# A change to a kernel

A Trainium2 kernel in raw Bass. Each change is traced through the code before it is run; then its result is given, and at the end why.

## The inputs

From the reference program:

~~~python
D_MODEL = 1024
BATCH = 1
SEQ = 512
DEPTH = 1
N_META = 16
EPS = 1e-6
POOL_WINDOWS = (2, 4, 8, 16)
N_POOL_GROUPS = 4
D_POOL = D_MODEL // 2
POOL_GROUP = D_POOL // N_POOL_GROUPS
N_HEADS = 8
D_LAT = D_MODEL // 8
N_IDX_HEADS = 8
D_IDX = 32
INDEX_SCALE = (N_IDX_HEADS ** -0.5) * (D_IDX ** -0.5)
ATTN_SCALE = D_LAT ** -0.5
Q_BLOCK = 128
TOP_K_MAX = 256
D_CONV = D_MODEL // 2
CONV_WIDTH = 3
N_BRANCH = 3
D_FF = -(-8 * D_MODEL // (3 * 256)) * 256
SPLITS = (D_POOL, N_HEADS * D_LAT, D_LAT, N_IDX_HEADS * D_IDX, D_IDX,
          N_IDX_HEADS, D_CONV, D_CONV, D_CONV, N_BRANCH * D_MODEL)
N_IN = sum(SPLITS)
PLE_DIM = 256
HEAD_DIM = 64
FOX_HEADS = 8
SB_HEADS = 8
FOX_WIDTH = FOX_HEADS * HEAD_DIM
SB_WIDTH = SB_HEADS * HEAD_DIM
D_FF_2 = 2816
FORGET_BIAS_INIT = 2.0
IN_SIZES = (FOX_WIDTH, FOX_WIDTH, FOX_WIDTH, FOX_HEADS, SB_WIDTH, SB_WIDTH, SB_WIDTH, D_MODEL, D_MODEL)
IN_WIDTH = 3 * FOX_WIDTH + FOX_HEADS + 3 * SB_WIDTH + 2 * D_MODEL
def setup_inputs(seed=0):
    out = dict(first_inputs(seed))
    for name, value in second_inputs(seed + 1).items():
        if name != "x":
            out[name + "_2"] = value
    return out
def setup_inputs(seed=0):
    import zlib
    import numpy as np
    out = dict(_drawn_inputs(seed))
    spreads = {}
    factors = {'b_gate': 8.0,
     'kv_norm_g': 3.856,
     'ffn1_norm_2': 2.801,
     'forget_bias_2': 45.992,
     'q_norm_2': 8.0,
     'k_norm_2': 8.0,
     'ffn2_norm_2': 3.363,
     'ple_norm_2': 54.576}
    for name, (base, spread) in spreads.items():
        noise = np.random.default_rng([zlib.crc32(name.encode()), seed]).standard_normal(out[name].shape)
        drawn = base * np.exp(spread * noise) if base else spread * noise
        out[name] = __import__('jax').numpy.asarray(drawn.astype(out[name].dtype))
    for name, factor in factors.items():
        out[name] = (out[name] * factor).astype(out[name].dtype)
    return out
~~~

## The kernel

This version passes the check below. Parts that the changes do not touch are left out, as marked.

~~~python
from contextlib import ExitStack
import concourse.bass as bass
from concourse import mybir
F32 = mybir.dt.float32
F32R = mybir.dt.float32r
ACT = mybir.ActivationFunctionType
ALU = mybir.AluOpType
AX = mybir.AxisListType
P = 128
D = 1024
DK = D // P
T = 512
META = 16
TM = T + META
HALF = TM // 2
ROW = 576
QB = T // P
CH = 2048
CW = CH // DK
EPS = 1e-6
HEADS = 8
D_LAT = 128
ATTN_SCALE = D_LAT ** -0.5
D_IDX = 32
# ... lines 25 to 28 left out
HEAD_DIM = 64
DOWN_K = (8, 8, 6)
NEG = -1.0e30
UNITS = 4
Z_TOP = 60.0
TAKEN = -3.0e38
O_U, O_Q, O_C, O_QI, O_KI, O_CB, O_CC, O_CU, O_G = 0, 512, 1536, 1664, 1920, 1960, 2472, 2984, 3496
KW = D_IDX + HEADS
S_FQ, S_FK, S_FV, S_FL, S_SQ, S_SK, S_SV, S_GF, S_GS = 0, 512, 1024, 1536, 1544, 2056, 2568, 3080, 4104
# ... lines 38 to 40 left out
C_FQ, C_FK, C_FL, C_FV, C_SQ, C_SK, C_SV, C_GF, C_GS, C_MX, C_O2 = 106, 108, 110, 111, 113, 115, 117, 119, 123, 127, 131
C_PG, C_PP, N_CHUNKS = 169, 173, 174
V_N1, V_N2, V_FIN, V_F1, V_MX, V_F2, V_PL, V_BG, V_PS, V_CW, V_KV, V_QN, V_KN, V_ROWS, V_FP = (
    0, 8, 16, 24, 32, 40, 48, 56, 80, 84, 96, 97, 98, 99, 99)
SB_STEPS, _n = [], 0
# ... lines 46 to 50 left out
SCORES = [(q, h, k0, min(k0 + w, META + P * (q + 1)))
# ... lines 52 to 59 left out
def build(nc, I, out):
    with ExitStack() as ctx:
        def sb(name, shape, dt=F32):
            return ctx.enter_context(nc.sbuf_tensor(name, shape, dt))
        def sem(name):
            return ctx.enter_context(nc.semaphore(name))
# ... lines 66 to 71 left out
        raw = sb("raw", [P, 2, CH])
        whi = sb("whi", [P, 2, CH], F32R)
        wlo = sb("wlo", [P, 2, CH], F32R)
# ... lines 75 to 79 left out
        ident = sb("ident", [P, P])
        identr = sb("identr", [P, P], F32R)
        ones = sb("ones", [P, P])
        causalr = sb("causalr", [P, P], F32R)
        strictr = sb("strictr", [P, P], F32R)
# ... lines 85 to 144 left out
        qF = at("qF", 0, [P, 4, T])
        kF = at("kF", 2048, [P, 4, T])
        qS = at("qS", 4096, [P, 4, T])
        kS = at("kS", 6144, [P, 4, T])
        yfh = at("yfh", 0, [P, 4, T], F32R)
        yfl = at("yfl", 2048, [P, 4, T], F32R)
        ysh = at("ysh", 4096, [P, 4, T], F32R)
        ysl = at("ysl", 6144, [P, 4, T], F32R)
        vF = at("vF", 8192, [P, QB, HEADS, P], F32R)
        qt1 = [at(f"qt1{z}", 12288 + 2048 * z, [P, T], F32R) for z in range(2)]
        qt2 = [at(f"qt2{z}", 12800 + 2048 * z, [P, T], F32R) for z in range(2)]
        kt1 = [at(f"kt1{z}", 13312 + 2048 * z, [P, T], F32R) for z in range(2)]
        kt2 = [at(f"kt2{z}", 13824 + 2048 * z, [P, T], F32R) for z in range(2)]
        vS = at("vS", 16384, [P, QB, T])
# ... lines 159 to 161 left out
        fpT = [at("fpT0", 18432, [P, QB, T]), at("fpT1", 20480, [P, QB, T])]
        rtq = at("rtq", 22528, [P, 4, T])
        pu = at("pu", 22528, [P, UNITS, T])
        sel = at("sel", 24576, [P, HEADS, P])
# ... lines 166 to 169 left out
        sq1 = [at(f"sq1{z}", 25600 + 1536 * z, [P, T], F32R) for z in range(2)]
        sk1 = [at("sk10", 26112, [P, T], F32R), nc.alloc_sbuf_tensor_at("sk11", [P, T], F32R, offset=first_start)]
        sk2 = [at("sk20", 26624, [P, T], F32R), nc.alloc_sbuf_tensor_at("sk21", [P, T], F32R, offset=ssum_start)]
# ... lines 173 to 175 left out
        m2l = at("m2l", 20480, [P, DK, T], F32R)
        sg = at("sg", 0, [P, DK, T])
        pTh = at("pTh", 4096, [P, 2, T], F32R)
        pTl = at("pTl", 5120, [P, 2, T], F32R)
        ptT = at("ptT", 7168, [P, 2, T])
        ps = ctx.enter_context(nc.psum_tensor("ps", [P, 8, 512], F32))
        raw_in = [sem("raw_in0"), sem("raw_in1")]
# ... lines 183 to 188 stand in the diff
        x_in = [sem(f"x_in{n}") for n in range(DK)]
        lat_in, lat_hi, lat_lo = [sem("lat_in0"), sem("lat_in1")], sem("lat_hi"), sem("lat_lo")
        vec_in, misc_in = sem("vec_in"), sem("misc_in")
        hq_ln = sem("hq_ln")
        sq_done, ssum_done, xh_done, x_split = sem("sq_done"), sem("ssum_done"), sem("xh_done"), sem("x_split")
        ss_done, rt_done, rs_done = sem("ss_done"), sem("rt_done"), sem("rs_done")
        dve_seq = sem("dve_seq")
        act_seq = sem("act_seq")
        ks_hi, ks_lo, qi_hi, qst_hi, qst_lo, wi_turned, wi_done = (
            sem("ks_hi"), sem("ks_lo"), sem("qi_hi"), sem("qst_hi"), sem("qst_lo"), sem("wi_turned"), sem("wi_done"))
        sc_zero = sem("sc_zero")
        s_ready, relu_done, score_acc = sem("s_ready"), sem("relu_done"), sem("score_acc")
        csq_done, css_done, crt_done, c_done, c_turned, ctok_done = (
            sem("csq_done"), sem("css_done"), sem("crt_done"), sem("c_done"), sem("c_turned"), sem("ctok_done"))
        pooled_done, mix_done, ah_done, a_split = sem("pooled_done"), sem("mix_done"), sem("ah_done"), sem("a_split")
        co_done, coh_done, co_split = sem("co_done"), sem("coh_done"), sem("co_split")
        sig_done, mul_done, m_done, mh_done, m_split = (
            sem("sig_done"), sem("mul_done"), sem("m_done"), sem("mh_done"), sem("m_split"))
        silu_done, h_done, h_hi, h_split = sem("silu_done"), sem("h_done"), sem("h_hi"), sem("h_split")
        xn_done, gain_done = sem("xn_done"), sem("gain_done")
# ... lines 209 to 215 stand in the diff
            sem("fz_done"), sem("ft_done"), sem("f_done"), sem("f_hi"), sem("f_rows"), sem("f_lo"))
        v_hi, st_zero = sem("v_hi"), sem("st_zero")
        z_capped, sp_done = sem("z_capped"), sem("sp_done")
        p_in, ph_done, p_split = sem("p_in"), sem("ph_done"), sem("p_split")
        o_done, o_out = sem("o_done"), sem("o_out")
        def bank(c, t):
            return 2 * t if isinstance(c, int) and (C_GB <= c < C_WB or C_SQ <= c < C_MX) else 4 * (c % 2) + 2 * t
        def n_cols(c):
# ... lines 224 to 227 left out
            for d in C_D:
                if d <= c < d + 12 and (c - d) % 3 == 2:
                    return DOWN_K[2] * CW
            return CH
        def raw_level(c, per, i):
            return lin(32 * (c // 2 + c % 2), 16 * per, i)
        def score_bank(n):
            return 2 * (n % 4) + 1
        def turn_bank(n):
# ... lines 237 to 246 stand in the diff
        w1 = I["w_in"][0].rearrange(kin, p=P)
        w2 = I["w_in_2"][0].rearrange(kin, p=P)
        block = ctx.enter_context(nc.Block())
        @block.sync
        def _(sp):
            def slot(c, k, w):
                return raw[:, c % 2, 0:k * w].rearrange("p (k n) -> p k n", k=k)
            def load(c, parts, per=0, i=None):
                if c >= 2:
                    sp.wait_ge(w_lo, lin(c - 1, per, i))
                    sp.sem_inc(raw_taken, 1)
                for dst, src in parts:
                    sp.dma_start(dst, src).then_inc(raw_in[c % 2], 16)
            def square(c, w, at_col, per=0, i=None):
                s = slot(c, DK, CW)
                sel = slice(at_col, at_col + CW) if isinstance(at_col, int) else bass.ds(sp.snap(at_col), CW)
                load(c, [(s[:, 0:4], w[:, 0:4, sel]), (s[:, 4:8], w[:, 4:8, sel])], per, i)
            def two(c, wa, wb, at_col, per, i):
                s = slot(c, DK, CW)
                sel = bass.ds(sp.snap(at_col), CW)
                load(c, [(s[:, 0:4], wa[:, :, sel]), (s[:, 4:8], wb[:, :, sel])], per, i)
            def ffn(f, gate, up, down):
                with sp.Fori(0, FK // 2) as i:
                    for j in range(2):
                        c = C_F[f] + j
                        s = slot(c, DK, CW)
                        sel = bass.ds(sp.snap(i * CW + P * j), P)
                        load(c, [(s[:, :, 0:P], gate[:, :, sel]), (s[:, :, P:CW], up[:, :, sel])], 2, i)
                with sp.Fori(0, 2) as i:
                    for j in range(2):
                        sel = bass.ds(sp.snap(i * (2 * CW) + j * CW), CW)
                        for r, kn in enumerate(DOWN_K):
                            c = C_D[f] + 3 * j + r
                            s = slot(c, kn, CW)
                            k0, hk = sum(DOWN_K[:r]), kn // 2
                            load(c, [(s[:, 0:hk], down[:, k0:k0 + hk, sel]),
                                     (s[:, hk:kn], down[:, k0 + hk:k0 + kn, sel])], 6, i)
            half = DK // 2 * (P + KW)
# ... lines 285 to 295 left out
            with sp.Fori(0, 2) as i:
                for q in range(2):
                    c = C_AC + 3 * q
                    square(c, w1, i * (2 * CW) + (O_G + CW * q), 6, i)
                    square(c + 1, w1, i * (2 * CW) + (O_G + 2 * D + CW * q), 6, i)
                    two(c + 2, wa, wc, i * (2 * CW) + CW * q, 6, i)
            wb = I["w_b"][0].rearrange(kin, p=P)
            for j in range(4):
                square(C_GB + j, w1, O_G + D + CW * j)
            with sp.Fori(0, 2) as i:
                for q in range(2):
                    square(C_WB + q, wb, i * (2 * CW) + CW * q, 2, i)
            wo = I["w_o"][0].rearrange(kin, p=P)
            with sp.Fori(0, 2) as i:
                for j in range(2):
                    square(C_O + j, wo, i * (2 * CW) + CW * j, 2, i)
            gu = I["w_gate_up"][0].rearrange(kin, p=P)
            ffn(0, gu[:, :, 0:D_FF], gu[:, :, D_FF:2 * D_FF], I["w_down"][0].rearrange(kin, p=P))
            ffn(1, I["ffn1_w_gate_2"][0].rearrange(kin, p=P), I["ffn1_w_up_2"][0].rearrange(kin, p=P),
                I["ffn1_w_down_2"][0].rearrange(kin, p=P))
            for c0, o in ((C_FQ, S_FQ), (C_FK, S_FK)):
                for j in range(2):
# ... lines 318 to 326 stand in the diff
                for q in range(2):
                    two(C_MX + q, wf, ws, i * (2 * CW) + CW * q, 2, i)
            wo2 = I["w_out_2"][0].rearrange(kin, p=P)
            with sp.Fori(0, 2) as i:
                for j in range(2):
                    square(C_O2 + j, wo2, i * (2 * CW) + CW * j, 2, i)
# ... lines 333 to 335 left out
            for j in range(4):
                square(C_PG + j, wg, CW * j)
                if j == 1:
                    sp.wait_ge(tile_done, 2 * C_PG)
                    sp.dma_start(ptT[:], I["p"].rearrange("(k p) t -> p k t", p=P)).then_inc(p_in, 16)
# ... lines 341 to 343 left out
            for n in range(DK):
                sp.wait_ge(o_done, n + 1)
# ... lines 346 to 348 left out
        def _(pool):
# ... lines 350 to 361 left out
            def low(c, per=0, i=None):
                n = n_cols(c) // 4
                pool.wait_ge(w_hi, lin(c + 1, per, i))
                for part in range(4):
                    cs = slice(n * part, n * part + n)
                    ins = pool.tensor_tensor(wlo[:, c % 2, cs], raw[:, c % 2, cs], whi[:, c % 2, cs].bitcast(F32), ALU.subtract)
                ins.then_inc(w_lo, 1)
# ... lines 369 to 374 left out
            half = DK // 2 * (P + KW)
            pool.wait_ge(lat_hi, 1)
            pool.tensor_tensor(wlo[:, 0, 0:half], raw[:, 0, 0:half], whi[:, 0, 0:half].bitcast(F32), ALU.subtract).then_inc(lat_lo, 1)
            pool.wait_ge(w_hi, C_LAT + 1)
            pool.tensor_tensor(wlo[:, 0, half:2 * half], raw[:, 0, half:2 * half], whi[:, 0, half:2 * half].bitcast(F32),
                               ALU.subtract).then_inc(w_lo, 1)
            low(C_QI)
# ... lines 382 to 387 left out
            pool.memset(sel[:], 0.0).then_inc(consts, 1)
            for z in range(2):
                pool.wait_ge(consts, 10 + z)
                pool.memset(kt2[z][far(z), :].bitcast(F32), 0.0).then_inc(consts, 1)
            for z, first in enumerate((0, 32, 64, 96)):
                pool.wait_ge(consts, 12 + z)
                pool.affine_select(out=sel[:], in_=sel[:], compare_op=ALU.not_equal, fill=1.0, base=-first,
                                   pattern=[[-1, HEADS], [0, P]], channel_multiplier=1).then_inc(consts, 1)
# ... lines 396 to 412 stand in the diff
            pool.wait_ge(st_zero, 2)
            def fox_pair(i):
# ... lines 415 to 440 stand in the diff
            low(C_PP)
        @block.tensor
        def _(pe):
            def passes(o, s, w_of, xhi, xlo, first, last):
                pe.matmul(o, w_of(whi), xhi, start=first, stop=False)
                pe.matmul(o, w_of(whi), xlo, start=False, stop=False)
                return pe.matmul(o, w_of(wlo), xhi, start=False, stop=last)
# ... lines 448 to 450 left out
            def chunk(c, hi, lo, per=0, i=None, X=None, full=(False, False), widths=(P, P), between=None, steps=None, ready=None):
# ... lines 452 to 454 left out
                else:
                    pe.wait_ge(w_lo, lin(c + 1, per, i))
                for t in range(2):
# ... lines 458 to 462 left out
                    for k in range(DK):
# ... lines 464 to 470 left out
                        if full[t]:
                            for z in range(2):
                                cs = slice(HALF * z, HALF * z + HALF)
                                mm = passes(ps[0:m, b + z, 0:HALF], s, w_of, hi[:, k, cs], lo[:, k, cs], k == 0, k == DK - 1)
                        else:
                            cs = slice(0, T) if hi.shape[2] == T else slice(META, TM)
                            mm = passes(ps[0:m, b, :], s, w_of, hi[:, k, cs], lo[:, k, cs], k == 0, k == DK - 1)
# ... lines 478 to 483 left out
            THIRDS = (2, 5, DK - 1)
            def norm_sums(S, c):
                pe.wait_ge(ssum_done, 9 * (S + 1))
                if S == 0:
                    for z in range(2):
                        mm = pe.matmul(ps[:, 5 + 2 * z, 0:HALF], ones[:], ssum[:, HALF * z:HALF * z + HALF], start=True, stop=True)
                else:
                    mm = pe.matmul(ps[:, bank(c + 1, 0) + 1, :], ones[:], ssum[:, META:TM], start=True, stop=True)
                if S == 2:
                    pe.wait_ge(ssum2_done, 9)
                    mm = pe.matmul(ps[:, bank(c + 1, 1) + 1, :], ones[:], ssum2, start=True, stop=True)
                mm.then_inc(ss_done, 1)
            def pair(c, hi_a, lo_a, hi_b, lo_b, per, i):
                s = c % 2
                pe.wait_ge(w_lo, lin(c + 1, per, i))
                for t in range(2):
                    pe.wait_ge(acc_free, lin(2 * (c - 2) + t + 1, 2 * per, i))
                    for z, (h, l) in enumerate(((hi_a, lo_a), (hi_b, lo_b))):
                        for k in range(4):
                            o = CW * (4 * z + k) + P * t
                            mm = passes(ps[:, bank(c, t) + z, :], s, lambda wt: wt[:, s, o:o + P],
# ... lines 505 to 589 left out
            def attention(A, read, scores, key_tiles, value_piece, bank_left, extra=0):
                def qk(n):
                    if n >= 2:
                        pe.wait_ge(A[read], n - 1)
                    scores(n).then_inc(A["lg_ready"], 1)
                def step(n):
                    if n + 2 < QB * HEADS:
                        qk(n + 2)
                    h, q = divmod(n, QB)
                    if 1 <= n <= QB * HEADS:
                        pe.wait_ge(A["pt_copy_a"], n)
                        if extra:
                            pe.wait_ge(A["pt_copy_d"], n)
                    if h >= 1:
                        if q == 0:
                            bank_left(h - 1)
                        value_piece(h - 1, q).then_inc(A["pv_ready"], 1)
                    if n < QB * HEADS:
                        pe.wait_ge(A["p_ready"], n + 1)
                        key_tiles(n, q).then_inc(A["pt_ready"], 1)
                return qk, step
            A = att["dsa"]
# ... lines 612 to 662 left out
            for q in range(QB):
                mm = pe.transpose(ps[:, 1, P * q:P * q + P], rs[:, META + P * q:META + P * q + P], ident[:])
# ... lines 665 to 671 left out
            def tokens(c, steps=None):
                s = c % 2
                pe.wait_ge(w_lo, c + 1)
                for t in range(2):
                    pe.wait_ge(acc_free, 2 * (c - (1 if c >= C_SQ else 2)) + t + 1)
                    for z in range(2):
                        q = 2 * t + z
                        o = ps[:, bank(c, t), CW * z:CW * z + CW]
                        for k in range(DK):
# ... lines 681 to 684 left out
                            mm = pe.matmul(o, tl, ch, start=False, stop=k == DK - 1)
                            if z and k == DK - 1:
                                mm.then_inc(tile_done, 1)
                            if steps and (z, k) in ((0, 4), (1, 2), (1, DK - 1)):
                                steps(t, THIRDS[((0, 4), (1, 2), (1, DK - 1)).index((z, k))])
            pe.wait_ge(w_lo, C_FL + 1)
            pe.wait_ge(acc_free, 2 * (C_FL - 2) + 1)
            for k in range(DK):
                mm = passes(ps[0:HEADS, bank(C_FL, 0), :], 0, lambda wt: wt[:, C_FL % 2, HEADS * k:HEADS * k + HEADS],
                            xh[:, k, META:TM], xl[:, k, META:TM], k == 0, k == DK - 1)
            mm.then_inc(tile_done, 2)
            head_sums(6)
            head_sums(7)
            tokens(C_FV)
            tokens(C_FV + 1)
            F = att["fox"]
            def row(h):
                return HEAD_DIM * (h % 2)
            def fox_scores(n):
                h, q = divmod(n, QB)
# ... lines 705 to 711 stand in the diff
                return pe.matmul(ps[:, b, P * q:w], identr[:], causalr[:], start=False, stop=True, skip_group_check=True)
            def fox_qk(n):
                if n >= 2:
                    pe.wait_ge(F["exp_done"], n - 1)
                fox_scores(n).then_inc(F["lg_ready"], 1)
            def fox_piece(h, j):
                o = ps[:, out_bank(h), P * j:T]
                if j == 0:
                    pe.wait_ge(F["pt_copy_a"], QB * (h + 1))
                    pe.wait_ge(F["pt_copy_d"], QB * (h + 1))
                    if h >= 2:
                        pe.wait_ge(F["y_sum"], h - 1)
                pe.matmul(o, vF[:, j, h, :], fpTh[:, j, P * j:T], start=j == 0, stop=False)
                pe.matmul(o, vF[:, j, h, :], fpTl[:, j, P * j:T], start=False, stop=j == QB - 1).then_inc(F["pv_ready"], 1)
            def fox_step(n):
                h, q = divmod(n, QB)
                if n + 2 < QB * HEADS:
                    fox_qk(n + 2)
                if n < QB * HEADS:
                    if n >= 2:
                        pe.wait_ge(F["pt_copy_a"], n - 1)
                        pe.wait_ge(F["pt_copy_d"], n - 1)
                    pe.wait_ge(F["p_ready"], n + 1)
                    for j in range(q + 1):
                        mm = pe.transpose(ps[:, turn_bank(n), P * j:P * j + P], pu[:, n % UNITS, P * j:P * j + P], ident[:])
# ... lines 737 to 757 stand in the diff
            fox_qk(0)
            fox_qk(1)
            for j in range(6):
# ... lines 761 to 794 stand in the diff
                for q in range(2):
                    pair(C_MX + q, yfh, yfl, ysh, ysl, 2, i)
            with pe.Fori(0, 2) as i:
                for j in range(2):
                    chunk(C_O2 + j, m2h, m2l, 2, i, ready=DK)
            ffn(2, 4, 4)
            chunk(C_PG, xh, xl, X=5, between=lambda: norm_sums(5, C_PG))
# ... lines 802 to 805 left out
            pe.wait_ge(w_lo, C_PP + 1)
            pe.wait_ge(acc_free, 2 * C_PP)
            for n in range(DK):
                if n >= 4:
                    pe.wait_ge(acc_free, 2 * C_PP + n - 3)
                for k in range(2):
                    o = D * k + P * n
                    mm = passes(ps[:, 2 * (n % 4) + 1, :], 0, lambda wt: wt[:, C_PP % 2, o:o + P],
# ... lines 814 to 816 left out
        def _(act):
# ... lines 818 to 832 left out
            def square(n, per=0, i=None, lo=META):
                act.activation(sq[:, lo:TM], one(hT, lin(n, per, i))[:, lo:TM], ACT.Square).then_inc(sq_done, 1)
# ... lines 835 to 964 left out
            def copy_turned(A, n, bank_no, turned, heads_kept):
                h, q = divmod(n, QB)
                act.wait_ge(A["pt_ready"], n + 1)
                if heads_kept == 2 and h >= 2:
                    act.wait_ge(A["pv_ready"], QB * (h - 1))
                if heads_kept == 1 and h >= 1:
                    act.wait_ge(A["pv_ready"], n - QB + 1)
                act.activation(turned[:, 0:q + 1, P * q:P * q + P],
                               ps[:, bank_no, 0:P * (q + 1)].rearrange("p (j t) -> p j t", j=q + 1),
                               ACT.Copy).then_inc(A["pt_copy_a"], 1)
            A = att["dsa"]
# ... lines 976 to 1043 left out
            act.activation(fFs[:], fF[:], ACT.Copy).then_inc(f_hi, 1)
            act.wait_ge(consts, 16)
            for z in range(2):
                act.activation(kt2[z][far(z).start:far(z).start + HEADS, :], fF[:], ACT.Copy).then_inc(f_rows, 1)
            def values_high(c, j):
                for t in range(2):
                    act.wait_ge(tile_done, 2 * c + t + 1)
                    for z in range(2):
                        q = 2 * t + z
                        ins = act.activation(vF[:, q, 4 * j:4 * j + 4, 0:HEAD_DIM],
# ... lines 1054 to 1086 stand in the diff
                    act.wait_ge(F["pt_ready"], n - UNITS + 1)
                act.wait_ge(F["lg_ready"], n + 1)
                probabilities(F, n, ps[:, 2 * (n % 2) + 1, 0:w], pu[:, n % UNITS, 0:w])
            def pair_high(A, hi, n):
                if n % (2 * QB) == QB - 1 and n >= QB:
                    h = n // QB - 1
                    act.wait_ge(A["pv_ready"], QB * (h + 1))
                    act.activation(hi[:, h // 2, :], ps[:, 7, :], ACT.Copy).then_inc(A["hi_done"], 1)
            def fox_pair(i):
                act.wait_ge(F["y_sum"], 2 * i + 2)
                act.activation(yfh[:, i, :], ysum, ACT.Copy).then_inc(F["hi_done"], 1)
            def fox_step(n):
                h, q = divmod(n, QB)
                if n < QB * HEADS:
                    copy_turned(F, n, turn_bank(n), fpTh, 1)
                if n + 2 < QB * HEADS:
                    fox_unit(n + 2)
                if n % (2 * QB) == QB and n > QB:
                    fox_pair(n // (2 * QB) - 1)
                if q == QB - 1 and h >= 1:
                    act.wait_ge(F["pv_ready"], QB * h)
                    if h >= 2:
# ... lines 1109 to 1129 stand in the diff
                act.activation(t, t, ACT.Exp).then_inc(act_seq, 1)
                act.wait_ge(act_seq, 3 + n)
                act.activation(t, t, ACT.Ln, bias=ones[:, 0:1]).then_inc(sp_done, 1)
            def sb_unit(n):
                t = pu[:, n % UNITS, 0:P * (n % QB + 1)]
                act.wait_ge(B["lg_read"], n + 1)
                act.activation(t, t, ACT.Exp).then_inc(B["p_ready"], 1)
# ... lines 1137 to 1152 stand in the diff
                        sb_step(n)
                    if third < 3:
                        high_part(C_GF + j + 1, third)
            high(C_MX + 1)
            act.preload_act_table_set("sigmoid_and_others")
            act.wait_ge(acc_free, 2 * C_MX)
            with act.Fori(0, 2) as i:
# ... lines 1160 to 1182 left out
        def _(dve):
            steps = [0]
            def link(ins):
                ins.then_inc(dve_seq, 1)
                steps[0] += 1
                dve.wait_ge(dve_seq, steps[0])
# ... lines 1189 to 1434 left out
                dve.tensor_scalar(probs, probs, rden[:, n:n + 1], None, ALU.mult).then_inc(A["p_ready"], 1)
            A = att["dsa"]
# ... lines 1437 to 1537 left out
            def values_low(c, j):
                for t in range(2):
                    dve.wait_ge(v_hi, 2 * j + t + 1)
                    for z in range(2):
                        q = 2 * t + z
                        hs = slice(4 * j, 4 * j + 4)
                        ins = stt(vF[:, q, hs, HEAD_DIM:P], ps[:, bank(c, t), CW * z:CW * z + CW].rearrange("p (h d) -> p h d", h=4),
# ... lines 1545 to 1565 left out
                dve.tensor_tensor(ysum[near(h), :], ps[0:HEAD_DIM, out_bank(h), :], yhalf[0:HEAD_DIM, :], ALU.add).then_inc(F["y_sum"], 1)
            def pair_low(A, hi_part, lo_part, n):
                if n % (2 * QB) == QB - 1 and n >= QB:
                    h = n // QB - 1
                    dve.wait_ge(A["hi_done"], h // 2 + 1)
                    dve.tensor_tensor(lo_part[:, h // 2, :], ps[:, 7, :], hi_part[:, h // 2, :].bitcast(F32),
                                      ALU.subtract).then_inc(A["y_split"], 1)
            def fox_step(n):
                if n + 2 < QB * HEADS:
                    fox_least(n + 2)
                if n < QB * HEADS:
                    fox_low(n)
                if n + 2 < QB * HEADS:
                    fox_share(n + 2)
                if n % QB == QB - 1 and n >= QB:
                    fox_sum(n // QB - 1)
            def sb_projection(c, t):
                if c < C_SK:
                    done(c, t)
                    stt(qS[:, 2 * (c - C_SQ) + t, :], ps[:, bank(c, t), :], HEAD_DIM ** -0.5, rsx,
                        ALU.mult, ALU.mult).then_inc(acc_free, 1)
                elif c < C_SV:
# ... lines 1588 to 1593 stand in the diff
            for j in range(6):
                for third in range(6):
# ... lines 1596 to 1625 stand in the diff
                        scaled(gates[:, 2 * j + third // 3, :], C_GF + j, third // 3)
                    for n in SB_STEPS[6 * j + third]:
                        sb_step(n)
            with dve.Fori(0, 2) as i:
                for q in range(2):
                    c = C_MX + q
                    for t in range(2):
# ... lines 1633 to 1641 left out
                        dve.tensor_tensor(g, g, g2, ALU.add).then_inc(m_done, 1)
# ... lines 1643 to 1689 left out
~~~

## The check

Each version is built for the chip and then run in the instruction-level simulator with its race detector on. The run must end, and the outputs must be finite and agree with the reference within bounds. A version can fail by a data race, a semaphore race, a deadlock, NaN or inf, wrong values, a read of memory that it has not written, or a refusal by the build. The simulator fills memory that was never written with NaN and refuses most reads of bytes that still belong to an earlier tile.

## Change 1, to the kernel above

~~~diff
--- before.py
+++ after.py
@@ -183,6 +183,7 @@
         raw_taken = sem("raw_taken")
         w_hi = sem("w_hi")
         w_lo = sem("w_lo")
+        hi_part, lo_part = sem("hi_part"), sem("lo_part")
         tile_done = sem("tile_done")
         acc_free = sem("acc_free")
         consts, ones_done = sem("consts"), sem("ones_done")
@@ -209,7 +210,7 @@
         sq2_done, ssum2_done, ms2_done, rt2_done = sem("sq2_done"), sem("ssum2_done"), sem("ms2_done"), sem("rt2_done")
         att = {k: {n: sem(f"{k}_{n}") for n in (
             "lg_ready", "mx_done", "lg_read", "exp_done", "p_ready", "pt_ready", "pt_copy_a", "pt_copy_d", "pv_ready", "hi_done",
-            "y_split", "st_hi", "st_lo", "o_half", "y_sum")} for k in ("dsa", "fox", "sb")}
+            "y_split", "st_hi", "st_lo", "st_dup0", "st_dup1", "o_half", "y_sum")} for k in ("dsa", "fox", "sb")}
         hq_done, hq_ss, hq_rt, hq_out = sem("hq_done"), sem("hq_ss"), sem("hq_rt"), sem("hq_out")
         rtok_turned, rtok_done = sem("rtok_turned"), sem("rtok_done")
         fz_done, ft_done, f_done, f_hi, f_rows, f_lo = (
@@ -237,10 +238,16 @@
             return 5 - n % 2
         def out_bank(h):
             return 7 - h % 2
+        def sb_bank(n):
+            return (1, 3, 4)[n % 3]
+        def sb_turn_bank(n):
+            return 5 + n % 2
         def near(h):
             return slice(HEAD_DIM * (h % 2), HEAD_DIM * (h % 2) + HEAD_DIM)
         def far(h):
             return slice(HEAD_DIM * (1 - h % 2), HEAD_DIM * (1 - h % 2) + HEAD_DIM)
+        def part_rows(part):
+            return (0, 3, 6, DK)[part], (0, 3, 6, DK)[part + 1]
         def stacked_at(n):
             return (n + 6) // QB if n % QB == 2 and n + 6 < QB * HEADS else None
         kin = "(k p) n -> p k n"
@@ -318,9 +325,41 @@
                     square(c0 + j, w2, o + CW * j)
             s = slot(C_FL, DK, HEADS)
             load(C_FL, [(s[:, 0:4], w2[:, 0:4, S_FL:S_FL + HEADS]), (s[:, 4:8], w2[:, 4:8, S_FL:S_FL + HEADS])])
-            for c0, o, n in ((C_FV, S_FV, 2), (C_SQ, S_SQ, 2), (C_SK, S_SK, 2), (C_SV, S_SV, 2), (C_GF, S_GF, 4), (C_GS, S_GS, 4)):
-                for j in range(n):
-                    square(c0 + j, w2, o + CW * j)
+            def doubled(A, h, k1, q1=None, q2=None):
+                z = h % 2
+                there = A[f"st_dup{z}"]
+                sp.wait_ge(A["st_hi"], 2 * h + 2)
+                sp.dma_start(k1[z][far(h), :].bitcast(F32), k1[z][near(h), :].bitcast(F32)).then_inc(there, 16)
+                if q2 is not None:
+                    sp.dma_start(q2[z][near(h), :].bitcast(F32), q1[z][near(h), :].bitcast(F32)).then_inc(there, 16)
+                    sp.dma_start(q2[z][far(h), :].rearrange("p (q t) -> p q t", q=QB).bitcast(F32),
+                                 sel[far(h), h:h + 1, :].to_broadcast([HEAD_DIM, QB, P])).then_inc(there, 16)
+            def second(i):
+                square(C_SQ + i, w2, S_SQ + CW * i)
+            F, B = att["fox"], att["sb"]
+            square(C_FV, w2, S_FV)
+            square(C_FV + 1, w2, S_FV + CW)
+            second(0)
+            sp.wait_ge(consts, 16)
+            doubled(F, 0, kt1, qt1, qt2)
+            second(1)
+            doubled(F, 1, kt1, qt1, qt2)
+            second(2)
+            for j in range(6):
+                for third in range(6):
+                    if stacked_at(6 * j + third) is not None:
+                        doubled(F, stacked_at(6 * j + third), kt1, qt1, qt2)
+                    if third == 3:
+                        second(j + 3)
+                    if j == 4 and third in (0, 3):
+                        doubled(B, third // 3, sk1)
+            for j in range(5):
+                for third in range(6):
+                    for n in SB_STEPS[6 * j + third]:
+                        if stacked_at(n) is not None:
+                            doubled(B, stacked_at(n), sk1)
+                    if third == 3:
+                        second(j + 9)
             wf = I["w_branch_fox_2"][0].rearrange(kin, p=P)
             ws = I["w_branch_sb_2"][0].rearrange(kin, p=P)
             with sp.Fori(0, 2) as i:
@@ -396,17 +435,28 @@
             low(C_FL)
             low(C_FV)
             low(C_FV + 1)
-            def stack_low(A, h, q, k, q1, k1, k2, chunks):
+            def stack_low(A, h, q, k, q1, k1, k2, low_sem, level):
                 z, r = h % 2, near(h)
-                pool.wait_ge(w_lo, chunks)
-                pool.wait_ge(A["st_hi"], 3 * h + 2)
+                pool.wait_ge(low_sem, level)
+                pool.wait_ge(A["st_hi"], 2 * h + 2)
                 pool.tensor_tensor(q1[z][far(h), :], q[r, h // 2, :], q1[z][r, :].bitcast(F32), ALU.subtract).then_inc(A["st_lo"], 1)
                 pool.tensor_tensor(k2[z][r, :], k[r, h // 2, :], k1[z][r, :].bitcast(F32), ALU.subtract).then_inc(A["st_lo"], 1)
                 pool.wait_ge(A["st_lo"], 2 * h + 2)
+            def low_of_part(c, part):
+                k0, k1 = part_rows(part)
+                if part < 2:
+                    pool.wait_ge(hi_part, 2 * (c - C_SQ - 1) + part + 1)
+                else:
+                    pool.wait_ge(w_hi, c + 1)
+                half = CW * (k1 - k0) // 2
+                for z in range(2):
+                    cs = slice(CW * k0 + half * z, CW * k0 + half * z + half)
+                    ins = pool.tensor_tensor(wlo[:, c % 2, cs], raw[:, c % 2, cs], whi[:, c % 2, cs].bitcast(F32), ALU.subtract)
+                ins.then_inc(lo_part if part < 2 else w_lo, 1)
             F = att["fox"]
-            stack_low(F, 0, qF, kF, qt1, kt1, kt2, C_SQ)
+            stack_low(F, 0, qF, kF, qt1, kt1, kt2, w_lo, C_SQ)
             low(C_SQ)
-            stack_low(F, 1, qF, kF, qt1, kt1, kt2, C_SQ + 1)
+            stack_low(F, 1, qF, kF, qt1, kt1, kt2, w_lo, C_SQ + 1)
             pool.wait_ge(f_lo, 2)
             for z in range(2):
                 pool.memset(sk2[z][far(z), :].bitcast(F32), 0.0).then_inc(st_zero, 1)
@@ -415,26 +465,29 @@
                 pool.wait_ge(F["hi_done"], i + 1)
                 pool.tensor_tensor(yfl[:, i, :], ysum, yfh[:, i, :].bitcast(F32), ALU.subtract).then_inc(F["y_split"], 1)
                 pool.wait_ge(F["y_split"], i + 1)
+            def lowered(c, third):
+                return (lo_part, 2 * (c - C_SQ - 1) + third) if 0 < third < 3 else (w_lo, c if third == 0 else c + 1)
+            B = att["sb"]
             for j in range(6):
                 for third in range(6):
-                    n = 6 * j + third
+                    n, c = 6 * j + third, C_SQ + j + 1
                     if n % (2 * QB) == QB and n > QB:
                         fox_pair(n // (2 * QB) - 1)
                     if stacked_at(n) is not None:
-                        stack_low(F, stacked_at(n), qF, kF, qt1, kt1, kt2, C_SQ + j + (1 if third < 3 else 2))
-                    if third == 2:
-                        low(C_SQ + j + 1)
-            B = att["sb"]
-            stack_low(B, 0, qS, kS, sq1, sk1, sk2, C_GF + 1)
-            stack_low(B, 1, qS, kS, sq1, sk1, sk2, C_GF + 1)
+                        stack_low(F, stacked_at(n), qF, kF, qt1, kt1, kt2, *lowered(c, third))
+                    if third < 3:
+                        low_of_part(c, third)
+                    if j == 4 and third in (0, 3):
+                        stack_low(B, third // 3, qS, kS, sq1, sk1, sk2, *lowered(c, third + 1))
             fox_pair(3)
             for j in range(8):
                 for third in range(6):
+                    c = C_GF + j + 1
                     for n in SB_STEPS[6 * j + third]:
                         if stacked_at(n) is not None:
-                            stack_low(B, stacked_at(n), qS, kS, sq1, sk1, sk2, C_GF + j + (1 if third < 3 else 2))
-                    if third == 2 and j < 7:
-                        low(C_GF + j + 1)
+                            stack_low(B, stacked_at(n), qS, kS, sq1, sk1, sk2, *lowered(c, third))
+                    if third < 3 and j < 7:
+                        low_of_part(c, third)
             run(C_MX, C_D[2], 2)
             run(C_D[2], C_PG, 6)
             run(C_PG, C_PP, 2)
@@ -705,7 +758,8 @@
                 w, z = P * (q + 1), h % 2
                 b = 2 * (n % 2) + 1
                 if q == 0:
-                    pe.wait_ge(F["st_hi"], 3 * h + 3)
+                    pe.wait_ge(F["st_hi"], 2 * h + 2)
+                    pe.wait_ge(F[f"st_dup{z}"], 48 * (h // 2) + 48)
                     pe.wait_ge(F["st_lo"], 2 * h + 2)
                 pe.matmul(ps[:, b, 0:w], qt1[z][:, P * q:P * q + P], kt1[z][:, 0:w], start=True, stop=False, skip_group_check=True)
                 pe.matmul(ps[:, b, 0:w], qt2[z][:, P * q:P * q + P], kt2[z][:, 0:w], start=False, stop=False, skip_group_check=True)
@@ -737,21 +791,43 @@
                     mm.then_inc(F["pt_ready"], 1)
                 if h >= 1:
                     fox_piece(h - 1, q)
-            def turn(n, q):
-                for j in range(q + 1):
-                    mm = pe.transpose(ps[:, 5, P * j:P * j + P], pu[:, n % UNITS, P * j:P * j + P], ident[:])
-                return mm
-            def value_piece(v):
-                def piece(h, j):
-                    o, r = ps[row(h):row(h) + HEAD_DIM, 7, :], row(h)
-                    return pe.matmul(o[:, P * j:T], v[:, j, HEAD_DIM * h:HEAD_DIM * h + HEAD_DIM],
-                                     fpT[h % 2][:, j, P * j:T], start=j == 0, stop=j == QB - 1)
-                return piece
-            def pair_split(A):
-                def wait(h):
+            B = att["sb"]
+            def sb_qk(n):
+                h, q = divmod(n, QB)
+                w, z, b = P * (q + 1), h % 2, sb_bank(n)
+                if n >= 3:
+                    pe.wait_ge(B["lg_read"], n - 2)
+                if q == 0:
+                    pe.wait_ge(B["st_hi"], 2 * h + 2)
+                    pe.wait_ge(B[f"st_dup{z}"], 16 * (h // 2) + 16)
+                    pe.wait_ge(B["st_lo"], 2 * h + 2)
+                pe.matmul(ps[:, b, 0:w], sq1[z][:, P * q:P * q + P], sk1[z][:, 0:w], start=True, stop=False, skip_group_check=True)
+                pe.matmul(ps[:, b, 0:w], sq1[z][:, P * q:P * q + P], sk2[z][:, 0:w], start=False, stop=False, skip_group_check=True)
+                pe.matmul(ps[:, b, P * q:w], identr[:], strictr[:], start=False, stop=True,
+                          skip_group_check=True).then_inc(B["lg_ready"], 1)
+            def sb_piece(h, j):
+                r = near(h)
+                if j == 0:
+                    pe.wait_ge(B["pt_copy_a"], QB * (h + 1))
                     if h % 2 == 0 and h:
-                        pe.wait_ge(A["y_split"], h // 2)
-                return wait
+                        pe.wait_ge(B["y_split"], h // 2)
+                pe.matmul(ps[r, 7, P * j:T], vS[:, j, HEAD_DIM * h:HEAD_DIM * h + HEAD_DIM], fpT[h % 2][:, j, P * j:T],
+                          start=j == 0, stop=j == QB - 1).then_inc(B["pv_ready"], 1)
+            def sb_step(n):
+                h, q = divmod(n, QB)
+                if n + 3 < QB * HEADS:
+                    sb_qk(n + 3)
+                if n < QB * HEADS:
+                    if n == 1:
+                        pe.wait_ge(F["y_sum"], HEADS)
+                    if n >= 2:
+                        pe.wait_ge(B["pt_copy_a"], n - 1)
+                    pe.wait_ge(B["p_ready"], n + 1)
+                    for j in range(q + 1):
+                        mm = pe.transpose(ps[:, sb_turn_bank(n), P * j:P * j + P], pu[:, n % UNITS, P * j:P * j + P], ident[:])
+                    mm.then_inc(B["pt_ready"], 1)
+                if h >= 1:
+                    sb_piece(h - 1, q)
             pe.wait_ge(hq_rt, 8)
             pe.wait_ge(f_rows, 2)
             pe.wait_ge(f_lo, 2)
@@ -761,34 +837,22 @@
                 c = C_SQ + j
                 def run(t, k):
                     if k in THIRDS:
-                        fox_step(6 * j + 3 * t + THIRDS.index(k))
+                        third = 3 * t + THIRDS.index(k)
+                        fox_step(6 * j + third)
+                        if j == 5 and 2 <= third < 5:
+                            if third == 2:
+                                pe.wait_ge(st_zero, 2)
+                                pe.wait_ge(F["exp_done"], QB * HEADS)
+                            sb_qk(third - 2)
                 if c < C_SV:
                     chunk(c, xh, xl, steps=run)
                 else:
                     tokens(c, steps=run)
-            B = att["sb"]
-            def sb_scores(n):
-                h, q = divmod(n, QB)
-                w, z = P * (q + 1), h % 2
-                b = 2 * (n % 2) + 1
-                if q == 0:
-                    pe.wait_ge(B["st_hi"], 3 * h + 3)
-                    pe.wait_ge(B["st_lo"], 2 * h + 2)
-                pe.matmul(ps[:, b, 0:w], sq1[z][:, P * q:P * q + P], sk1[z][:, 0:w], start=True, stop=False, skip_group_check=True)
-                pe.matmul(ps[:, b, 0:w], sq1[z][:, P * q:P * q + P], sk2[z][:, 0:w], start=False, stop=False, skip_group_check=True)
-                return pe.matmul(ps[:, b, P * q:w], identr[:], strictr[:], start=False, stop=True, skip_group_check=True)
-            qk, step = attention(B, "lg_read", sb_scores, turn, value_piece(vS), pair_split(B))
-            pe.wait_ge(st_zero, 2)
-            pe.wait_ge(F["exp_done"], QB * HEADS)
-            qk(0)
-            qk(1)
-            pe.wait_ge(acc_free, 2 * C_GF)
-            pe.wait_ge(F["y_sum"], HEADS)
             for j in range(8):
                 def run(t, k):
                     if k in THIRDS:
                         for n in SB_STEPS[6 * j + 3 * t + THIRDS.index(k)]:
-                            step(n)
+                            sb_step(n)
                 chunk(C_GF + j, xh, xl, steps=run)
             pe.wait_ge(B["y_split"], 4)
             with pe.Fori(0, 2) as i:
@@ -1054,33 +1118,27 @@
                                              ps[:, bank(c, t), CW * z:CW * z + CW].rearrange("p (h d) -> p h d", h=4),
                                              ACT.Copy, scale=rtok[:, q:q + 1])
                     ins.then_inc(v_hi, 1)
-            def stack_high(A, h, q, k, q1, k1, q2=None):
+            def stack_high(A, h, q, k, q1, k1):
                 z, r = h % 2, near(h)
                 if h >= 2:
                     act.wait_ge(A["lg_ready"], QB * (h - 1))
                 act.wait_ge(hq_out, 5 + h // 2)
                 act.activation(q1[z][r, :], q[r, h // 2, :], ACT.Copy).then_inc(A["st_hi"], 1)
                 act.activation(k1[z][r, :], k[r, h // 2, :], ACT.Copy).then_inc(A["st_hi"], 1)
-                if q2 is not None:
-                    act.activation(q2[z][r, :], q[r, h // 2, :], ACT.Copy)
-                    act.activation(q2[z][far(h), :].rearrange("p (q t) -> p q t", q=QB),
-                                   sel[far(h), h:h + 1, :].to_broadcast([HEAD_DIM, QB, P]), ACT.Copy)
-                act.activation(k1[z][far(h), :], k[r, h // 2, :], ACT.Copy).then_inc(A["st_hi"], 1)
             F = att["fox"]
-            stack_high(F, 0, qF, kF, qt1, kt1, qt2)
+            stack_high(F, 0, qF, kF, qt1, kt1)
             high(C_SQ)
-            stack_high(F, 1, qF, kF, qt1, kt1, qt2)
+            stack_high(F, 1, qF, kF, qt1, kt1)
             act.wait_ge(rtok_done, 1)
             values_high(C_FV, 0)
             values_high(C_FV + 1, 1)
             def high_part(c, part):
-                k0, k1 = (0, 3, 6, DK)[part:part + 2]
+                k0, k1 = part_rows(part)
                 if part == 0:
                     act.wait_ge(raw_in[c % 2], raw_level(c, 0, None))
                     act.wait_ge(tile_done, 2 * (c - 1))
-                ins = act.activation(whi[:, c % 2, CW * k0:CW * k1], raw[:, c % 2, CW * k0:CW * k1], ACT.Copy)
-                if part == 2:
-                    ins.then_inc(w_hi, 1)
+                act.activation(whi[:, c % 2, CW * k0:CW * k1], raw[:, c % 2, CW * k0:CW * k1],
+                               ACT.Copy).then_inc(hi_part if part < 2 else w_hi, 1)
             def fox_unit(n):
                 w = P * (n % QB + 1)
                 if n >= UNITS:
@@ -1109,21 +1167,10 @@
                         act.wait_ge(F["y_sum"], h - 1)
                     act.activation(yhalf[0:HEAD_DIM, :], ps[HEAD_DIM:P, out_bank(h - 1), :], ACT.Copy).then_inc(F["o_half"], 1)
                 if stacked_at(n) is not None:
-                    stack_high(F, stacked_at(n), qF, kF, qt1, kt1, qt2)
+                    stack_high(F, stacked_at(n), qF, kF, qt1, kt1)
             fox_unit(0)
             fox_unit(1)
             B = att["sb"]
-            for j in range(6):
-                for third in range(6):
-                    fox_step(6 * j + third)
-                    if third < 3:
-                        high_part(C_SQ + j + 1, third)
-                    if j == 5 and third == 0:
-                        act.wait_ge(acc_free, 2 * C_SV)
-                        act.wait_ge(f_lo, 2)
-                        stack_high(B, 0, qS, kS, sq1, sk1)
-                        stack_high(B, 1, qS, kS, sq1, sk1)
-            fox_pair(3)
             def softplus(n):
                 t = pu[:, n % UNITS, 0:P * (n % QB + 1)]
                 act.wait_ge(z_capped, n + 1)
@@ -1137,16 +1184,27 @@
             def sb_step(n):
                 pair_high(B, ysh, n)
                 if n < QB * HEADS:
-                    copy_turned(B, n, 5, fpT[n // QB % 2], 2)
+                    copy_turned(B, n, sb_turn_bank(n), fpT[n // QB % 2], 2)
+                if n + 3 < QB * HEADS:
+                    softplus(n + 3)
                 if n + 2 < QB * HEADS:
-                    softplus(n + 2)
-                if n + 1 < QB * HEADS:
-                    sb_unit(n + 1)
+                    sb_unit(n + 2)
                 if stacked_at(n) is not None:
                     stack_high(B, stacked_at(n), qS, kS, sq1, sk1)
-            softplus(0)
-            sb_unit(0)
-            softplus(1)
+            for j in range(6):
+                for third in range(6):
+                    fox_step(6 * j + third)
+                    if third < 3:
+                        high_part(C_SQ + j + 1, third)
+                    if j == 4 and third in (0, 3):
+                        act.wait_ge(acc_free, 2 * C_SV)
+                        act.wait_ge(f_lo, 2)
+                        stack_high(B, third // 3, qS, kS, sq1, sk1)
+                    if j == 5 and 2 <= third < 5:
+                        softplus(third - 2)
+                        if third > 2:
+                            sb_unit(third - 3)
+            fox_pair(3)
             for j in range(8):
                 for third in range(6):
                     for n in SB_STEPS[6 * j + third]:
@@ -1588,6 +1646,26 @@
                     scaled(kS[:, 2 * (c - C_SK) + t, :], c, t)
                 else:
                     tokens_half(vS, c, c - C_SV, t)
+            B = att["sb"]
+            def capped(n):
+                w = P * (n % QB + 1)
+                dve.wait_ge(B["lg_ready"], n + 1)
+                if n >= UNITS:
+                    dve.wait_ge(B["pt_ready"], n - UNITS + 1)
+                dve.tensor_scalar(pu[:, n % UNITS, 0:w], ps[:, sb_bank(n), 0:w], Z_TOP, None, ALU.min).then_inc(z_capped, 1)
+            def sb_unit(n):
+                w = P * (n % QB + 1)
+                z, R = ps[:, sb_bank(n), 0:w], pu[:, n % UNITS, 0:w]
+                dve.wait_ge(sp_done, n + 1)
+                link(dve.tensor_tensor(R, z, R, ALU.max))
+                link(dve.tensor_tensor_scan(R[:, ::-1], R[:, ::-1], R[:, ::-1], 0.0, ALU.add, ALU.bypass))
+                dve.tensor_tensor(R, z, R, ALU.subtract).then_inc(B["lg_read"], 1)
+            def sb_step(n):
+                if n + 3 < QB * HEADS:
+                    capped(n + 3)
+                pair_low(B, ysh, ysl, n)
+                if n + 2 < QB * HEADS:
+                    sb_unit(n + 2)
             for n in range(2):
                 fox_least(n)
                 fox_share(n)
@@ -1596,30 +1674,12 @@
                     if third % 3 == 2:
                         sb_projection(C_SQ + j, third // 3)
                     fox_step(6 * j + third)
-            B = att["sb"]
-            def capped(n):
-                w = P * (n % QB + 1)
-                dve.wait_ge(B["lg_ready"], n + 1)
-                if n >= UNITS:
-                    dve.wait_ge(B["pt_ready"], n - UNITS + 1)
-                dve.tensor_scalar(pu[:, n % UNITS, 0:w], ps[:, 2 * (n % 2) + 1, 0:w], Z_TOP, None, ALU.min).then_inc(z_capped, 1)
-            def sb_unit(n):
-                w = P * (n % QB + 1)
-                z, R = ps[:, 2 * (n % 2) + 1, 0:w], pu[:, n % UNITS, 0:w]
-                dve.wait_ge(sp_done, n + 1)
-                link(dve.tensor_tensor(R, z, R, ALU.max))
-                link(dve.tensor_tensor_scan(R[:, ::-1], R[:, ::-1], R[:, ::-1], 0.0, ALU.add, ALU.bypass))
-                dve.tensor_tensor(R, z, R, ALU.subtract).then_inc(B["lg_read"], 1)
-            def sb_step(n):
-                pair_low(B, ysh, ysl, n)
-                if n + 2 < QB * HEADS:
-                    capped(n + 2)
-                if n + 1 < QB * HEADS:
-                    sb_unit(n + 1)
-            dve.wait_ge(F["pt_ready"], QB * HEADS)
-            capped(0)
-            sb_unit(0)
-            capped(1)
+                    if j == 5 and 2 <= third < 5:
+                        if third == 2:
+                            dve.wait_ge(F["pt_ready"], QB * HEADS)
+                        capped(third - 2)
+                        if third > 2:
+                            sb_unit(third - 3)
             for j in range(8):
                 for third in range(6):
                     if third % 3 == 2:
~~~

### Trace

1. Hunks in order.
 - Semaphores `hi_part`, `lo_part`, and `st_dup0`/`st_dup1` in each `att` group.
 - `sb_bank(n)` = 1, 3, 4; `sb_turn_bank(n)` = 5, 6; `part_rows`.
 - sync: the chunk loads C_SQ to C_GS+3 are interleaved with `doubled`, SBUF-to-SBUF DMAs into kt1/qt2/sk1.
 - pool: `stack_low` takes a semaphore and level; `low_of_part` lowers weights in thirds; second-attention stacking moves to j == 4.
 - tensor: fox waits change; `sb_qk`, `sb_piece`, `sb_step` run three units ahead; sb units 0 to 2 start in j == 5.
 - scalar: `stack_high` keeps two copies; `high_part` increments per part; sb work moves forward.
 - vector: `capped`/`sb_unit` use the new banks and start in j == 5.

2. Are the DMA copies ordered after their source? `doubled` waits `A["st_hi"], 2 * h + 2`, and `stack_high` now increments twice per head, on q1 near and k1 near. Head 0 needs 2 and head 7 needs 16; both are exact. Both sources, q1 near and k1 near, are then complete. The third source, `sel`, has its last affine_select after `consts, 15`, giving 16, and `sp.wait_ge(consts, 16)` precedes the first copy.

3. Can they overwrite tiles still being read? For h = 2, scalar waits `lg_ready` >= 4 before `st_hi` rises, so all four scores of head 0 are finished. Those scores had waited for `st_dup0` >= 48, so the head-0 DMAs had also landed. Head 2 then needs 96. Odd heads use `st_dup1`. Three DMAs share one count, but only the full 48 is awaited and the next three start after it. The Trainium skill's DMA page warns of two in-flight DMAs sharing a semaphore when a partial sum is trusted; that case does not arise. The sb group moves one DMA per head: 16, 32, 48, 64 on each parity, matching `16 * (h // 2) + 16`.

4. Operand legality: source and destination of each DMA are F32 after `bitcast`, so there is no cast and sync may issue it. The broadcast of `sel` is [64, 4, 128], repeats only the source, and lands in 64 partitions of 512 elements. The q and k bits copied are already rounded values, and the selector is 0 or 1. All of qt2 is written, near and far; kt2 keeps its memset, f rows and low part.

5. Sync order, as a possible deadlock. `second(0)` loads 113 before `doubled(F, 0)`; scalar's first stack does not need a later load. At j = 0 third 3, `second(3)` loads 116 and needs `w_lo` 115, meaning chunk 114 lowered; pool does that at third 2 from a load made by `second(1)`. At j = 4 third 0, `doubled(B, 0)` waits for scalar, which waits `acc_free, 2 * C_SV` = 234, from vector's j = 3 third 5. Chunk 118 is already loaded. The loads total indices 0 to 13, hence 113 to 126, with 127 following in the Fori. No cycle appears.

6. Weight parts: C_SQ+1 = 114, so part 0 waits `hi_part` 1 and part 1 waits 2; chunk 115 waits 3 and 4. Scalar increments in the same order. Parts are 768, 768 and 512 columns, covering 2048. Part 2 increments `w_hi`, then `w_lo`, so tensor still waits for all parts: pool's last increment follows the others, each core on its own partitions. Reuse of wlo is guarded by scalar's `tile_done, 2 * (c - 1)` ahead of `hi_part`.

7. `lowered`: at j = 4, c = 118, third 0 gives (`lo_part`, 9), the part issued just before; third 3 gives (`w_lo`, 119), issued at third 2. At sb j = 0, third 0 gives `w_lo` 120, met by chunk 119. Only at j = 7 would thirds 1 and 2 ask for parts never made, and this needs a stacking step there.

8. Where do stacking steps lie? `stacked_at` is non-None for n = 2, 6, ..., 22, up to head 7. Sync repeats only `for j in range(5)` of `SB_STEPS`, so step 22 must lie in the first 30 entries. If it lay later, head 7 would never raise `st_dup1` to 64 and `sb_qk(28)` would wait for ever. The lines that fill `SB_STEPS` are left out; the printed code neither shows nor refutes this. It remains a risk, not a finding.

9. PSUM at the handover. Step 32 falls at j = 5 third 2, where `fox_piece(7, 0)` waits both copy counts to 32; banks 4 and 5 are then drained. `F["exp_done"]` 32 frees banks 1 and 3. `sb_qk(0..2)` use 1, 3, 4, while projections use banks 0 and 2. Turn 0 uses bank 5; turn 1 uses bank 6, the output of fox head 7, after `F["y_sum"], HEADS`. Value pieces use bank 7 from step 4. `sb_qk(3)` on bank 1 waits `lg_read` 1. Each reuse has its wait.

10. The removed `acc_free, 2 * C_GF` also covered vS. The first piece is step 4, after `y_sum` 8, whose `fox_sum(7)` follows the last vS projection on vector. The Trainium skill's PSUM page gives VectorE strict FIFO, and its VectorE page empties the pipe before the next operation starts, so this increment follows the vS writes. This removal closes.

11. pu slots: vector waits `F["pt_ready"]` 32 before `capped(0)`; `capped(4)` waits `pt_ready` 1. `softplus(0)` awaits `act_seq` 3, and no new increment appears before it.

12. Pipeline at n = 11: tensor `sb_qk(14)` needs `lg_read` 12, from vector step 9; vector `capped(14)` needs `pt_ready` 11, from tensor step 10; scalar `pair_high` needs `pv_ready` 8, from tensor step 11, itself needing `pt_copy_a` 10. Vector `pair_low` follows, then step 12 gets `y_split` 1. At the last step, 35, only the final split runs. At j = 5 thirds 2 to 4 each engine follows qk, capped, softplus, unit without a cycle.

13. Early writes to sq1 and sk1 at j = 4: sq1 begins at 25600, sel ends there, pu ends at 24576, and qt/kt end at 16384. sk2[1] overlays norm scratch and sk1[1] lies at `first_start`, both behind `f_lo, 2`. Some neighbouring allocations are left out.

14. Weighing: no printed line yields a certain fault. The riskiest new access is the DMA into qt2 and kt1, closed by `st_hi` through `lg_ready` and by the `st_dup` wait. The remaining danger is a hang if step 22 of `SB_STEPS` lies past third 29. The forecast is a pass.

Verdict before the run: it passes the check (chance of passing: 75 in 100).

### Result

The version passed the check. It also gave the right result on a Trainium2 chip.

## Why change 1 passed

A near version failed with a semaphore race:

~~~text
SemaphoreRace: PE (I-5431) waits for semaphore $203 fox_st_dup >= 48, which can be met by SP (I-653) (incremented it to 16), SP (I-654) (incremented it to 32), SP (I-655) (incremented it to 48) and also by SP (I-661) (incremented it to 64), SP (I-662) (incremented it to 80), SP (I-663) (incremented it to 96): on hardware the wait may pass after either.
~~~

From that version to this one (the hunks that bear on the fault; 2 others are left out):

~~~diff
--- before.py
+++ after.py
@@ -328,10 +328,11 @@
             def doubled(A, h, k1, q1=None, q2=None):
                 z = h % 2
+                there = A[f"st_dup{z}"]
                 sp.wait_ge(A["st_hi"], 2 * h + 2)
-                sp.dma_start(k1[z][far(h), :].bitcast(F32), k1[z][near(h), :].bitcast(F32)).then_inc(A["st_dup"], 16)
+                sp.dma_start(k1[z][far(h), :].bitcast(F32), k1[z][near(h), :].bitcast(F32)).then_inc(there, 16)
                 if q2 is not None:
-                    sp.dma_start(q2[z][near(h), :].bitcast(F32), q1[z][near(h), :].bitcast(F32)).then_inc(A["st_dup"], 16)
+                    sp.dma_start(q2[z][near(h), :].bitcast(F32), q1[z][near(h), :].bitcast(F32)).then_inc(there, 16)
                     sp.dma_start(q2[z][far(h), :].rearrange("p (q t) -> p q t", q=QB).bitcast(F32),
-                                 sel[far(h), h:h + 1, :].to_broadcast([HEAD_DIM, QB, P])).then_inc(A["st_dup"], 16)
+                                 sel[far(h), h:h + 1, :].to_broadcast([HEAD_DIM, QB, P])).then_inc(there, 16)
             def second(i):
                 square(C_SQ + i, w2, S_SQ + CW * i)
@@ -799,5 +800,5 @@
                 if q == 0:
                     pe.wait_ge(B["st_hi"], 2 * h + 2)
-                    pe.wait_ge(B["st_dup"], 16 * h + 16)
+                    pe.wait_ge(B[f"st_dup{z}"], 16 * (h // 2) + 16)
                     pe.wait_ge(B["st_lo"], 2 * h + 2)
                 pe.matmul(ps[:, b, 0:w], sq1[z][:, P * q:P * q + P], sk1[z][:, 0:w], start=True, stop=False, skip_group_check=True)
~~~

The weakest place is the completion count of the new copies that `doubled` issues from sync. Three DMAs per fox head raise one semaphore, and tensor trusts the total.

In the near version both parities shared `st_dup`. Head 0's wait was `>= 48`. Sync could issue head 1's three copies once `A["st_hi"]` reached 4, which does not depend on tensor having passed head 0's wait, nor on head 0's copies having landed. The message lists exactly that: increments to 16, 32, 48 and also to 64, 80, 96 can meet the wait. The DMA skill page gives the reason: completions of separate DMAs are unordered, so a later DMA's increments can fill the count while an earlier one's bytes are still missing.

`there = A[f"st_dup{z}"]` and `pe.wait_ge(F[f"st_dup{z}"], 48 * (h // 2) + 48)` hold it. On `st_dup0` the next increments belong to head 2, whose `st_hi` needs `act.wait_ge(A["lg_ready"], QB * (h - 1))`, that is 4. Tensor raises `lg_ready` only after passing head 0's wait. So when 48 is awaited, only head 0's three copies can have incremented. The sb group uses 16 per head on the same split: heads 0, 2, 4, 6 give 16, 32, 48, 64.

The trace in hindsight. The forecast was right. Step 3 decided it: it tied head 2's copies to `lg_ready` >= 4, hence to the passed wait for 48, and noted "Odd heads use `st_dup1`", the near version's missing line. Step 10 misreads its source: the VectorE page calls the drain a start-to-start gap and not a data-visibility fence, so the drain does not show that the `y_sum` increment follows the vS writes. What supports that removal is the strict FIFO that step 10 also cites, and the pass under the race detector. Step 12 says that only the final split runs at step 35, but tensor also runs `sb_piece(7, 3)` there, and scalar and vector wait for it.

Step 8 left a doubt that rested on the left-out lines filling `SB_STEPS`: whether step 22 lies within the first 30 entries. The completed run settles it, since head 7 otherwise never gets its copy and tensor waits for ever at 64. Step 13's doubt about left-out neighbouring allocations drew no fault from the run. The chip run also gave the right result.

To carry over. When engine copies become DMAs that raise a shared semaphore, check for each awaited count that every later DMA on that semaphore is ordered after the wait or after the increments that the wait counts; if one is ordered after neither, a cure is to issue it only after that wait or to give it another semaphore, as `st_dup1` does here.
